# A change to a kernel

A Trainium2 kernel in raw Bass. Each change is traced through the code before it is run; then its result is given, and at the end why.

## The inputs

From the reference program:

~~~python
D_MODEL = 1024
BATCH = 1
SEQ = 1024
DEPTH = 1
DEC_BATCH = 8
DEC_SEQ = 4
PAST_LEN = 4096
PAGE_SIZE = 128
HEAD_DIM = 64
ATT_HEADS = 8
ATT_KV_HEADS = 2
ATT_REP = ATT_HEADS // ATT_KV_HEADS
CMP_BLOCK = 32
CMP_STRIDE = 16
CMP_HIDDEN = 64
SEL_BLOCK = 64
SEL_TOPN = 16
WINDOW = 512
SEL_Q_BLOCK = 64
WIN_Q_BLOCK = 128
N_BUCKETS = 32
MAX_DISTANCE = 128
SSD_HEADS = 8
SSD_HEAD_DIM = 64
SSD_GROUPS = 2
SSD_REP = SSD_HEADS // SSD_GROUPS
SSD_STATE = 64
SSD_CONV = 4
SSD_CHUNK = 128
D_ATT = ATT_HEADS * HEAD_DIM
D_SSD = SSD_HEADS * SSD_HEAD_DIM
D_MIX = D_ATT + D_SSD
D_KV = ATT_KV_HEADS * HEAD_DIM
D_CONV = D_SSD + 2 * SSD_GROUPS * SSD_STATE
D_FF = ((8 * D_MODEL // 3 + 255) // 256) * 256
OFF_KV = D_ATT
OFF_GATE = OFF_KV + 6 * D_KV
OFF_Z = OFF_GATE + 3 * ATT_HEADS
OFF_XBC = OFF_Z + D_SSD
OFF_DT = OFF_XBC + D_CONV
D_IN = OFF_DT + SSD_HEADS
RMS_EPS = 1e-6
SEL_FORCE = 1e30
kernel_name = 'hymba_nsa_ssd_step'
~~~

The reference program's inputs, by name, type and shape:

~~~text
x_prompt: float32 [1, 1024, 1024]
x_sample: float32 [8, 4, 1024]
cache_k_cmp: float32 [1, 320, 128, 2, 64]
cache_v_cmp: float32 [1, 320, 128, 2, 64]
cache_k_sel: float32 [1, 320, 128, 2, 64]
cache_v_sel: float32 [1, 320, 128, 2, 64]
cache_k_win: float32 [1, 8, 512, 2, 64]
cache_v_win: float32 [1, 8, 512, 2, 64]
state_conv: float32 [1, 8, 3, 768]
state_ssm: float32 [1, 8, 8, 64, 64]
page_table: int32 [8, 32]
norm_mix: float32 [1, 1024]
w_in: float32 [1, 1024, 2592]
q_norm: float32 [1, 64]
k_norm: float32 [1, 64]
cmp_pe: float32 [1, 2, 32, 64]
cmp_w1: float32 [1, 2, 32, 64, 64]
cmp_w2: float32 [1, 2, 64, 64]
rel_bias: float32 [32, 8]
conv_w: float32 [1, 4, 768]
conv_b: float32 [1, 768]
dt_bias: float32 [1, 8]
a_log: float32 [1, 8]
d_skip: float32 [1, 8]
ssd_norm: float32 [1, 512]
w_out: float32 [1, 1024, 1024]
norm_ffn: float32 [1, 1024]
w_gate: float32 [1, 1024, 2816]
w_up: float32 [1, 1024, 2816]
w_down: float32 [1, 2816, 1024]
~~~

## The kernel

This version passes the check below. Parts that the changes do not touch are left out, as marked.

~~~python
import math
from collections import deque, namedtuple
from contextlib import ExitStack, contextmanager
import numpy as np
import concourse.bass as bass
from concourse import mybir
from concourse.alu_op_type import AluOpType as ALU
ACT = mybir.ActivationFunctionType
AX = mybir.AxisListType
F32 = mybir.dt.float32
U32 = mybir.dt.uint32
I32 = mybir.dt.int32
P = 128
DM, SEQ, DB, DS, PAST, PAGE = 1024, 1024, 8, 4, 4096, 128
HD, NH, NG, REP = 64, 8, 2, 4
CSTRIDE, CHID, SELB, TOPN, WIN = 16, 64, 64, 15, 512
NBUCK, MAXDIST = 32, 128
DKV = NG * HD
DATT, DSSD, DCONV = NH * HD, 512, 768
# ... lines 20 to 27 left out
NT = SEQ // P
NS = DB * DS
KT = DM // P
TOK = SEQ + NS
PER = 4
B4 = 4
BIASW = 384
F32R = mybir.dt.float32r
HI, LO = 0, 1
TERMS = ((HI, HI), (HI, LO), (LO, HI))
# ... lines 38 to 60 left out
    at, out = 0, []
# ... lines 62 to 87 left out
class Buffers:
    pass
@contextmanager
def stage(nc, names):
    with ExitStack() as ctx:
        found = {}
        nums = []
        for name in names.split():
            count = 1
            if "*" in name:
                name, count = name.split("*")
            sems = [ctx.enter_context(nc.semaphore(f"{name}_{i}")) for i in range(int(count))]
            nums += [x.num for x in sems]
            found[name] = sems[0] if count == 1 else sems
        yield named(**found)
        with nc.Block() as block:
            @block.sync
            def _(sp):
                nums.sort()
                first = 0
                for i in range(1, len(nums) + 1):
                    if i == len(nums) or nums[i] != nums[i - 1] + 1:
                        sp.sem_clear(range(nums[first], nums[i - 1] + 1))
                        first = i
class Chain:
    def __init__(self, engine, sem):
        self.engine, self.sem, self.n = engine, sem, 0
# ... lines 115 to 119 left out
Q_RAW, Q_UNITS = 2, 4
# ... lines 121 to 124 left out
W_RING, X_RING, EV_RING, RAW_RING = 3, 3, 3, 3
PIECE = TOK // 3
CONV, ROWS, ZGATE, NORM, SMALL = "conv", "rows", "z", "norm", "small"
# ... lines 128 to 139 left out
def load_table(sp, m, k, sem):
    g, rp = HEAD_PAIRS[k]
    for p0 in range(0, P, BCOPIES):
# ... lines 143 to 148 stand in the diff
    rows = [P] * NT + [NS]
    blocks = column_blocks()
    kind = [x[0] for x in blocks]
    items = [(b, p) for p in range(3) for b in range(W_RING)] + [(b, p) for b in range(W_RING, len(blocks)) for p in range(3)]
    N = len(items)
# ... lines 154 to 157 left out
    norms = [i for i, (b, p) in enumerate(items) if kind[b] == NORM]
# ... lines 159 to 170 left out
    TA, TB, SUMS, SIDE = m.bank[4], m.bank[5], m.bank[6], m.bank[7]
# ... lines 172 to 174 left out
    raw = a("w_in_raw", [P, RAW_RING, 4, P])
    u = a("u_parts_mix", [P, 2, KT, TOK], F32R)
    wp = a("w_in_parts", [P, W_RING, 2, KT, P], F32R)
    sq = a("squares", [P, 2, PIECE])
    rs = a("head_rstd", [P, 2, PIECE])
    early = Region(nc, m.att_end, m.end)
# ... lines 181 to 186 stand in the diff
    q_gain, k_gain = gains[:, KT:KT + 1], gains[:, KT + 1:KT + 2]
    x_rstd = d_("x_rstd", [P, NT + 1])
    b_ = Region(nc, m.kd_start, m.kd_end)
    x = b_("x_tile", [P, X_RING, DM])
# ... lines 191 to 204 left out
    N_CMP = SEQ // CSTRIDE
# ... lines 206 to 208 left out
    up = z_("second_half", [CHID, 2, NG, N_CMP + 2])
    hid = z_("hidden", [CHID, 2, NG, N_CMP])
# ... lines 211 to 240 left out
    staged_dmas = [16 * sum(1 for y, (b, i) in enumerate(staged) if y % 2 == k and (blocks[b][1], i) != (4, 0)) for k in range(2)]
    n_back = {(b, i): k for k, (b, i) in enumerate([(b, i) for b in backs for i in range(3)])}
    with stage(nc, "x_loaded*3 raw_landed*3 first_landed*3 w_first w_hi w_ready x_root x_scaled x_turned u_whole u_hi u_ready projected taken_a "
                   "taken_v squared summed rooted turned_back copied_back stored*2 stored_v kept consts_in rest_in gains_in gains_turned gains_ready warmed pages_in "
# ... lines 245 to 251 stand in the diff
            if q < 2:
                engine.wait_ge(s.w_first, q + 1)
            else:
                engine.wait_ge(s.w_ready, q - 1)
# ... lines 256 to 279 left out
        with nc.Block() as block:
# ... lines 281 to 386 left out
            def _(pe):
# ... lines 388 to 411 left out
                def head_sums(i):
                    x_ = norms.index(i)
                    pe.wait_ge(s.squared, x_ + 1)
                    if x_ >= 1:
                        pe.wait_ge(s.rooted, x_)
                    else:
                        pe.wait_ge(s.taken_cmp, 2)
                    nc.tensor.matmul(SUMS[:, 0:PIECE], c("head_ones"), sq[:, x_ % 2, :], start=True,
                                     stop=True).then_inc(s.summed, 1)
# ... lines 421 to 440 left out
                def compress(kv):
# ... lines 442 to 449 left out
                    for t in range(CSTRIDE):
                        for g in range(NG):
                            rows_ = slice(64 * g, 64 * g + 64)
                            mm = nc.tensor.matmul((SUMS, SIDE)[g][:, kv * P:kv * P + N_CMP + 2],
# ... lines 454 to 456 left out
                def project_hidden(kv):
                    pe.wait_ge(s.w2_loaded, 32)
                    pe.wait_ge(s.hidden_done, kv + 1)
                    for g in range(NG):
                        at = (2 + kv) * P + g * HD
                        mm = nc.tensor.matmul(SUMS[0:N_CMP, at:at + HD], hid[:, kv, g, :], w2[:, kv, :], start=True, stop=True)
# ... lines 463 to 479 left out
                for i, (b, p) in enumerate(items):
                    if i >= 4:
                        taken(pe, i - 4)
                    for k in range(KT):
                        if i < 3 * W_RING and k % 4 == 0:
                            pe.wait_ge(s.u_ready, 2 * needs_tile[p] + k // 4 + 1)
                        if p == 0 and k % 4 == 0:
                            parted(pe, 2 * b + k // 4)
# ... lines 488 to 493 stand in the diff
                    if i == 5:
# ... lines 495 to 509 left out
                        y.then_inc(s.state_turned, 1)
# ... lines 511 to 518 stand in the diff
                    for kv in range(2):
# ... lines 520 to 527 left out
            def _(act):
# ... lines 529 to 540 left out
                def w_hi(b, half):
# ... lines 542 to 603 left out
                def roots(i):
                    x_ = norms.index(i)
                    act.wait_ge(s.summed, x_ + 1)
                    if x_ >= 2:
                        taken(act, norms[x_ - 2])
                    nc.scalar.activation(rs[:, x_ % 2, :], SUMS[:, 0:PIECE], ACT.Sqrt, scale=1.0 / HD, bias=c("eps")).then_inc(s.rooted, 1)
# ... lines 610 to 661 left out
                for i, (b, p) in enumerate(items):
# ... lines 663 to 672 left out
                            hide(kv)
# ... lines 674 to 683 stand in the diff
                            w_hi(b2, 1)
# ... lines 685 to 691 left out
                    if SOFTPLUS + 2 <= i < SOFTPLUS + 8:
                        b2 = i - SOFTPLUS - 2
# ... lines 694 to 699 stand in the diff
                    width = sum(y[1] for y in blocks[b][2])
                    for half in range(2):
                        q = 2 * b + half
                        pool.wait_ge(s.w_hi, q + 1)
                        low = wp[:, b % W_RING, LO, 4 * half:4 * half + 4, 0:width]
                        if kind[b] == SMALL:
                            low = wp[:, b % W_RING, HI, 4 * half:4 * half + 4, width:2 * width]
                        nc.gpsimd.tensor_tensor(low, raw_of(q)[:, :, 0:width],
                                                wp[:, b % W_RING, HI, 4 * half:4 * half + 4, 0:width].bitcast(F32),
                                                ALU.subtract).then_inc(s.w_ready, 1)
# ... lines 710 to 722 left out
                for b in range(W_RING, len(blocks)):
# ... lines 724 to 729 stand in the diff
                def scale_x(j):
# ... lines 731 to 954 left out
    sb = Region(nc, m.work_end, m.mix_start)
# ... lines 956 to 960 left out
def stage_ssd(nc, io, m):
    c = m.c
    sb = Region(nc, m.qT_start, m.work_end - (RING - EARLY) * HW_ * 4)
# ... lines 964 to 978 left out
    sums = sb("dta_sums", [P, 3, NT, 8])
# ... lines 980 to 991 left out
    rows = [NS] + [P] * NT
# ... lines 993 to 1006 left out
    with stage(nc, "cmp_loaded padded zeroed db_ready sums_ready sums_taken ex_ready s0_turned s0_taken cm_ready cpad_ready diag_ready bm_ready "
# ... lines 1008 to 1010 left out
        with nc.Block() as block:
# ... lines 1012 to 1329 left out
            def _(sp):
# ... lines 1331 to 1334 left out
                for b in range(0, DB, 2):
                    sp.wait_ge(s.out_taken, b + 2)
                    for i in range(4):
# ... lines 1338 to 1360 stand in the diff
    cmp_keys = lambda t: 8 * t + 7
    keys_of = lambda t, branch: (t + 1) * P if branch == 0 else win_tiles(t) * P
    def pt_slot(F):
        x = F % SLOTS_P
# ... lines 1365 to 1390 left out
    for u in range(U + BEHIND):
        for i in range(4):
# ... lines 1393 to 1395 left out
            if len(pending) >= LAG + TOGETHER_P or (u, i) == (U + BEHIND - 1, 3):
                while len(pending) > (LAG if (u, i) != (U + BEHIND - 1, 3) else 0):
                    weighed_at[u, i].append(pending.popleft())
    ends_at = {step: [v for v, f in weighed_at[step] if f == len(fills(v)) - 1] for step in weighed_at}
    burst_end = {v: first_fill[weighed_at[step][-1][0]] + weighed_at[step][-1][1] + 1 for step in ends_at for v in ends_at[step]}
# ... lines 1401 to 1407 stand in the diff
            @block.sync
            def _(sp):
                def gates_by_row():
                    sp.wait_ge(s.gates_out, 16)
                    for b in range(DB):
                        for g in range(NG):
                            src = bass.AP(io.gate_dram.tensor, b * DS * 3 * NH + g * 3 * REP, [[3 * NH, DS], [3, REP], [1, 3]])
                            p0 = (b % B4) * 32 + g * 16
                            sp.dma_start(m.gate_rows[p0:p0 + 16, b // B4, :], src).then_inc(s.gates_in, 16)
                def sample_bias_tables(p0):
                    for q in range(DS):
                        sp.dma_start(m.srow[p0 + q * REP:p0 + (q + 1) * REP, :],
                                     bass.AP(m.bias_dram.tensor, (p0 // 16) % NG * REP * BCOPIES * BIASW + 127 - q,
# ... lines 1421 to 1427 stand in the diff
                        if u == 8 * (k - 1) + 5:
                            sp.wait_ge(s.prepared, 32 * (k - 1))
                            load_table(sp, m, k, s.table_in[k - 2])
# ... lines 1431 to 1438 left out
                sp.wait_ge(s.tables, 16 * 32)
                sp.wait_ge(s.gates_in, 16 * DB * NG)
            @block.tensor
            def _(pe):
# ... lines 1443 to 1449 stand in the diff
                    lo = (t + 1) * P - keys
# ... lines 1451 to 1455 left out
                    for out, k in parts:
                        for part in (HI, LO):
                            mm = nc.tensor.matmul(out, qs[:, u % Q_UNITS, part, i % 2, :], k, start=part == HI, stop=part == LO)
                    mm.then_inc(s.scored, 1)
                def turn(v, f):
                    t, g, rp = units[v]
                    F = first_fill[v] + f
# ... lines 1463 to 1471 left out
                def weigh(v, f):
                    t, g, rp = units[v]
                    F = first_fill[v] + f
                    copied(pe, F)
                    at = v % O_SLOTS * P
                    for k, (br, kt, col, width) in enumerate(fills(v)[f]):
                        x = (m.vc[0:width, g * HD:(g + 1) * HD] if br == CMP else
                             m.v[:, kt, 0 if br == SEL else 1, g * HD:(g + 1) * HD])
                        for r in range(2):
                            mm = nc.tensor.matmul(m.bank[7][64 * r:64 * r + 64, at:at + P], x, pt_slot(F)[0:width, k, r, :],
# ... lines 1482 to 1496 left out
            def copy(engine, v, f):
                F = first_fill[v] + f
# ... lines 1499 to 1509 left out
            def _(act):
                def exps(u, i):
# ... lines 1512 to 1522 left out
                    x.then_inc(s.exp_done, 1)
                for u in range(U + BEHIND):
                    for i in range(4):
# ... lines 1526 to 1529 left out
                        if u < U:
                            exps(u, i)
            @block.gpsimd
# ... lines 1533 to 1553 stand in the diff
                    t, g, rp = units[u]
                    gate = lambda r, br: m.gates[:, t, 3 * head(u, r) + br:3 * head(u, r) + br + 1]
                    pool.wait_ge(s.rated, 2 * u + 1)
# ... lines 1557 to 1559 left out
                    x.then_inc(s.scaled, 1)
                    pool.wait_ge(s.rated, 2 * u + 2)
# ... lines 1562 to 1568 left out
            def _(dve):
                chain = Chain(dve, s.dve_c)
                def prepare(u, i):
# ... lines 1572 to 1574 left out
                    table = m.table[:, k % 2, r, :]
                    keys = keys_of(t, branch)
                    br, ring = (SEL, psel) if branch == 0 else (WINB, pwc)
                    start, at = 1024 * (n % 2), cmp_at(n)
# ... lines 1579 to 1588 stand in the diff
                    if branch == 1:
# ... lines 1590 to 1638 left out
    comp = lambda u, qs=range(8): [("comp", u, q) for q in qs]
# ... lines 1640 to 1642 left out
    weights = lambda hb: [("weights", hb, i) for i in range(10)]
# ... lines 1644 to 1651 left out
    comp = lambda us: [("comp", u, sh, h) for u in us for sh in range(2) for h in range(2)]
# ... lines 1653 to 1667 left out
def sample_attention(nc, io, m, w):
    c = m.c
    order, chunks = sample_order(), sample_chunks()
    at = {fill: f for f, fill in enumerate(order)}
# ... lines 1672 to 1687 left out
    copies_before = [sum(1 for x in ACT_FILLS[:f + 1] if x == ACT_FILLS[f]) for f in range(n_fills)]
# ... lines 1689 to 1695 stand in the diff
            engine.wait_ge(s.used, at[fill] + 1)
        def chunk_here(engine, chunk):
            n = chunk_at[chunk]
            engine.wait_ge(m.ring_landed[n % RING], 16 * (n // RING + 1))
        def ring(chunk):
            return ring_slot(m, chunk_at[chunk])
        with nc.Block() as block:
            @block.sync
            def _(sp):
# ... lines 1705 to 1712 left out
                def store(hb):
                    sp.wait_ge(s.o_ready, hb + 1)
# ... lines 1715 to 1722 stand in the diff
                        sp.dma_start(w.w2[64 * g:64 * g + 64, kv, g * HD:(g + 1) * HD], io.cmp_w2[0, kv, :, :]
# ... lines 1724 to 1726 left out
                for i in range(4):
# ... lines 1728 to 1733 stand in the diff
                load_w_out()
# ... lines 1735 to 1922 left out
            def _(act):
# ... lines 1924 to 1939 left out
                def ssd_scale(j, g):
                    r, tile = (NS, NT) if j == 0 else (P, j - 1)
                    part = m.mix[0:r, tile, DATT + 256 * g:DATT + 256 * (g + 1)]
# ... lines 1943 to 1958 left out
                def raw_scores(hb, j):
# ... lines 1960 to 1964 left out
                    nc.scalar.activation(w.ss[:, DS + j * 512:DS + (j + 1) * 512], m.bank[(j + 1) % 2][:, :],
                                         ACT.Copy).then_inc(s.raw_taken, 1)
                def window_exp(hb):
                    act.wait_ge(s.w_ready, hb + 1)
                    nc.scalar.activation(w.sw[:, :], w.sw[:, :], ACT.Exp, bias=w.nm[:, hb, 1:2],
                                         accum_out=w.sum[:, hb, 1:2]).then_inc(s.w_exp, 1)
                def scores_exp(hb, e):
                    act.wait_ge(s.s_ready, hb + 1)
# ... lines 1973 to 1980 stand in the diff
                            ssd_scale(*scales.pop(0))
# ... lines 1982 to 2001 left out
            def _(dve):
# ... lines 2003 to 2115 left out
                def row_scales(hb):
                    dve.wait_ge(s.w_exp, hb + 1)
                    dve.wait_ge(s.s_exp, 4 * hb + 4)
                    rs, total = w.rs[:, hb, :], w.sum[:, hb, :]
# ... lines 2120 to 2124 left out
                def combine(hb):
                    used(dve, "weights", hb, 9)
                    o = w.os[:, hb, :]
                    chain(nc.vector.tensor_scalar(o, m.bank[6][:, 0:P], m.gate_rows[:, hb, 0:1], None, ALU.mult))
# ... lines 2129 to 2138 stand in the diff
                        group(first_of[f + 4], 0)
                    if f + 3 in first_of and first_of[f + 3] >= 2:
# ... lines 2141 to 2147 left out
                    for hb in range(2):
# ... lines 2149 to 2176 left out
                        if f == at["weights", hb, 9] + 2:
                            combine(hb)
# ... lines 2179 to 2195 stand in the diff
    w.pc = sb("p_cmp_s", [P, 256])
# ... lines 2197 to 2211 stand in the diff
    size = KT // 2 * QUARTER * 4
    place_token_sums(nc, m, m.base_end, m.base_end + 14 * size, m.base_end + 17 * size, m.mix_start)
    m.u1_end = m.base_end + 27 * size
    m.gate_raw = nc.alloc_sbuf_tensor_at("w_gate_raw", [P, KT, 2 * P], F32, offset=m.mix_start + size)
    first = Region(nc, m.mix_start + size + KT * 2 * P * 4, m.end)
    m.first_whole, m.first_wp = {}, {}
    for p in range(len(FIRST)):
# ... lines 2219 to 2227 stand in the diff
    xp = io.x_prompt.rearrange("o (n p) c -> p (o n) c", p=P)
    hp = io.h_dram[0:SEQ, :].rearrange("(n p) c -> p n c", p=P)
    n = NT + 1
# ... lines 2231 to 2237 stand in the diff
            def _(sp):
                def store(j):
                    sp.wait_ge(s.h_ready, 2 * j + 2)
                    sp.dma_start(hp[:, j, :] if j < NT else io.h_dram[SEQ:TOK, :], m.mix[0:rows[j], j, :]
                                 ).then_inc(s.h_early if j < 2 else s.h_stored, 16)
                for j in range(n):
                    if j >= 3:
                        sp.wait_ge(s.h_turned, 2 * (j - 2))
                    sp.dma_start(x[0:rows[j], j % 3, :], xp[:, j, :] if j < NT else
# ... lines 2247 to 2253 stand in the diff
                            sp.dma_start(m.mix[0:NS, NT, g * REP * HD:(g + 1) * REP * HD], rows_of_g).then_inc(s.o_loaded, 16)
# ... lines 2255 to 2258 left out
                sp.wait_ge(s.h_stored, 16 * (n - 4))
# ... lines 2260 to 2265 left out
            def _(act):
                chain = Chain(act, s.act_c)
                def mix_hi(j, halves=range(2)):
                    for h in halves:
                        if j == NT or h == 1:
                            act.wait_ge(s.turned, j + h if j < NT else j + h + 1)
                        if j >= 2:
                            act.wait_ge(s.mixed, 2 * (j - 1))
                        nc.scalar.activation(mT[:, j % 2, HI, 4 * h:4 * h + 4, 0:rows[j]], mixed_T(j, h),
                                             ACT.Copy).then_inc(s.mT_hi, 1)
                def statistics(j):
                    r = rows[j]
                    act.wait_ge(s.h_ready, 2 * j + 2)
# ... lines 2279 to 2290 stand in the diff
                    if j >= 1:
                        i = j - 1
                        statistics(i)
                        for p in {5: range(7)}.get(i, ()):
                            act.wait_ge(s.u_sum, 5)
                            x_hi = m.u[0, PRODUCTS[p], HI]
                            nc.scalar.activation(x_hi[:, :, :], m.u_whole[0, PRODUCTS[p]][:, :, :], ACT.Copy).then_inc(s.u_hi, 1)
                        for p in {NT - 2: range(len(FIRST))}.get(i, ()):
                            act.wait_ge(m.first_sum, sum(q in W_SUMS for q in FIRST[:p + 1]))
                            nc.scalar.activation(m.first_wp[p][:, HI, :, :], first_weights(m, p), ACT.Copy).then_inc(m.first_hi, 1)
            @block.tensor
            def _(pe):
                def turn(src, r, banks, sem, first=0):
                    for k in range(first, KT):
                        i = nc.tensor.transpose(m.bank[banks[k // 4]][:, (k % 4) * P:(k % 4) * P + r],
# ... lines 2306 to 2317 stand in the diff
                    if j >= 1:
                        pe.wait_ge(s.mT_ready, 2 * j)
                    turn(m.mix[0:rows[j], j, :], rows[j], (6, 7), s.turned, 0 if j == NT else 4)
                def turn_h(j):
                    pe.wait_ge(s.h_normed, j + 1)
                    if j >= 1:
# ... lines 2324 to 2349 stand in the diff
                    pe.wait_ge(s.u_split, p + 1)
                    for k in range(KT // 2):
                        for a, b in TERMS:
                            mm = nc.tensor.matmul(m.bank[FIRST_BANKS[i]][:, 0:QUARTER], m.first_wp[p][:, a, k, :], m.u[0, i, b][:, k, :],
                                                  start=(k == 0 and (a, b) == TERMS[0]), stop=(k == KT // 2 - 1 and (a, b) == TERMS[-1]))
                    mm.then_inc(m.first_done, 1)
                turn_h(n - 1)
            @block.gpsimd
            def _(pool):
                def early_sum(i, cols):
# ... lines 2360 to 2369 stand in the diff
                pool.wait_ge(s.u_whole, 2 * NT)
# ... lines 2371 to 2373 left out
            def _(dve):
                def mix_lo(j, halves=range(2)):
                    for h in halves:
                        dve.wait_ge(s.mT_hi, 2 * j + h + 1)
                        nc.vector.tensor_tensor(mT[:, j % 2, LO, 4 * h:4 * h + 4, 0:rows[j]], mixed_T(j, h),
                                                mT[:, j % 2, HI, 4 * h:4 * h + 4, 0:rows[j]].bitcast(F32),
                                                ALU.subtract).then_inc(s.mT_ready, 1)
                def early_sum(i):
                    _, a, b, op = next(u for u in U_SUMS if u[0] == i)
                    cols = slice(0, EARLY_COLS)
# ... lines 2384 to 2400 stand in the diff
                        mix_lo(j + 1)
                    if j >= 1:
                        i = j - 1
                        r = rows[i]
                        dve.wait_ge(s.x_loaded[i % 3], 16 * (i // 3 + 1))
                        for h in range(2):
                            dve.wait_ge(s.mixed, 2 * i + h + 1)
                            part = m.mix[0:r, i, h * 512:(h + 1) * 512]
                            nc.vector.tensor_tensor(part, m.bank[2 * (i % 2) + h][0:r, :],
                                                    x[0:r, i % 3, h * 512:(h + 1) * 512], ALU.add).then_inc(s.h_ready, 1)
# ... lines 2411 to 2453 left out
FT = DFF // P
QUARTER = TOK // 4
# ... lines 2456 to 2461 left out
FIRST, FIRST_BANKS = PRODUCTS[:3], {1: 6, 3: 7, 5: 2}
EARLY_POOL, EARLY_DVE, EARLY_COLS = (4, 7), (1, 3), NT * P - 3 * QUARTER
LATE_SUM_AT = {i: k + 1 for k, i in enumerate((1, 3, 6, 7))}
NC = DM // 2
# ... lines 2466 to 2475 left out
D_BANKS, D_REST_BANKS = (0, 6, 1, 7, 3, 2), (4, 5)
# ... lines 2477 to 2485 left out
    size = kh * QUARTER * 4
# ... lines 2487 to 2492 left out
        for part in (HI, LO):
# ... lines 2494 to 2496 left out
    rest = [(i, part) for i in range(1, 8) for part in (HI, LO) if not (part == LO and i in (2, 5, 6, 7))]
    for k, (i, part) in enumerate(rest):
# ... lines 2499 to 2513 left out
    top = Region(nc, m.first_end, m.end)
    up_raw = top("w_up_raw", [P, KT, 2 * P])
    raw = [m.gate_raw, up_raw]
# ... lines 2517 to 2523 left out
    low = Region(nc, m.base_start, m.base_end)
# ... lines 2525 to 2536 left out
    bank = lambda tg, i: m.bank[banks[tg][i]][:, 0:QUARTER]
# ... lines 2538 to 2830 left out
    g_x, g_lo, g_hi, w_x, w_lo, w_hi = [], [], [], [], [], []
# ... lines 2832 to 2839 left out
    rest = late("rest_parts", [P, FT, 2 * NS], F32R)
# ... lines 2841 to 2870 left out
    top = [("h", 0, q) for q in range(4)]
# ... lines 2872 to 3021 left out
        part, low = d.rest_y[0:NS, c * NC:(c + 1) * NC], d.rest_low[0:NS, :]
# ... lines 3023 to 3055 left out
class Region:
    def __init__(self, nc, start, end):
        self.nc, self.at, self.end = nc, start, end
    def __call__(self, name, shape, dtype=F32):
        size = int(np.prod(shape[1:])) * (2 if dtype == mybir.dt.bfloat16 else 4)
        t = self.nc.alloc_sbuf_tensor_at(name, list(shape), dtype, offset=self.at)
        self.at += -(-size // 32) * 32
        assert self.at <= self.end, (name, self.at, self.end)
        return t
# ... lines 3065 to 3067 left out
        self.bank = [self.psum[:, i * 512:(i + 1) * 512] for i in range(8)]
        start, end = -(-nc.sbuf_base // 32) * 32, nc.sbuf_usable_end // 32 * 32
        self.base_start = start
        sb = Region(nc, start, end)
# ... lines 3072 to 3079 left out
        self.ssdg = sb("ssd_gain", [P, DSSD // P])
# ... lines 3081 to 3088 left out
        self.base_end = sb.at
# ... lines 3090 to 3114 left out
        self.mix_start = end - (NT + 1) * DM * 4
        self.work_end = self.mix_start - 8960
# ... lines 3117 to 3119 left out
    def c(self, name):
        a, b = CONST_COLS[name]
        return self.consts[:, a:b]
# ... lines 3123 to 3129 left out
          nc.semaphore("q_first") as m.q_first, nc.semaphore("o_stored") as m.o_stored, nc.semaphore("ssm_loaded") as m.ssm_loaded,
# ... lines 3131 to 3172 left out
~~~

## The check

Each version is built for the chip and then run in the instruction-level simulator with its race detector on. The run must end, and the outputs must be finite and agree with the reference within bounds. A version can fail by a data race, a semaphore race, a deadlock, NaN or inf, wrong values, a read of memory that it has not written, or a refusal by the build. The simulator fills memory that was never written with NaN and refuses most reads of bytes that still belong to an earlier tile.

## Change 1, to the kernel above

~~~diff
--- before.py
+++ after.py
@@ -143,6 +143,18 @@
         at = (g * REP + 2 * rp) * BCOPIES * BIASW + 127 - p0
         sp.dma_start(m.table[p0:p0 + BCOPIES, k % 2, :, SEQ - 256:SEQ],
                      bass.AP(m.negbias_dram.tensor, at, [[BIASW - 1, BCOPIES], [BCOPIES * BIASW, 2], [1, 256]])).then_inc(sem, 16)
+RING_P, CC, Q_AHEAD = 3, 640, 2
+def place_prompt_attention(nc, m):
+    sb = Region(nc, m.prompt_att_start, m.work_end)
+    w = m.att = Buffers()
+    w.psel = sb("p_sel", [P, RING_P, 2, SEQ])
+    w.pwc = sb("p_win_cmp", [P, RING_P, 2, CC + P])
+    w.qs = sb("q_parts", [P, Q_UNITS, 2, 2, P], F32R)
+    U = NT * NG * 2
+    w.negmax = sb("neg_max", [P, U, 2, 3])
+    w.sums = sb("row_sums", [P, U, 2, 3])
+    w.scale = sb("row_scale", [P, U, 2, 3])
+    return w
 def stage_project(nc, io, m):
     c = m.c
     n = NT + 1
@@ -181,6 +193,7 @@
     m.qd = early("q_twice", [P, Q_RAW, 2, P])
     m.table = early("bias_table", [P, 2, 2, SEQ])
     m.prompt_att_start = early.at
+    att = place_prompt_attention(nc, m)
     d_ = Region(nc, m.sample_end, m.z_start)
     ss = d_("x_stats", [P, 8])
     gains = d_("gains", [P, KT + 2])
@@ -245,7 +258,7 @@
                    "filled bias_mm bias_row bias_stored page_float page_row padded tapped conv_done silu_done "
                    "state_loaded state_turned state_taken tail_kept tail_turned tail_taken tail_stored keys_done keys_hi keys_split small_folded "
                    "w1_loaded w2_loaded pe_loaded pe_put cmp_summed shifted added hidden_done projected_cmp taken_cmp kc_stats "
-                   "kc_root kc_normed kc_turned low_ready log_ready head_decay bias_loaded act_c dve_c") as s:
+                   "kc_root kc_normed kc_turned low_ready log_ready head_decay bias_loaded first_hi act_c dve_c") as s:
         def landed(q):
             return s.first_landed[q] if q < RAW_RING else s.raw_landed[q % RAW_RING]
         def parted(engine, q):
@@ -488,6 +501,8 @@
                         mm = product(i, k)
                         if k == 3 and (i, 0) in turn_at:
                             turn_x(turn_at[i, 0])
+                        if k == 3 and i - 1 in norms:
+                            head_sums(i - 1)
                     mm.then_inc(s.projected, 1)
                     if (i, 1) in turn_at:
                         turn_x(turn_at[i, 1])
@@ -511,8 +526,6 @@
                     if i == last_item[6]:
                         pe.wait_ge(s.page_row, 1)
                         turn_tails()
-                    if i - 1 in norms:
-                        head_sums(i - 1)
                     for b2 in backs:
                         if back_at[b2] <= i < back_at[b2] + 3:
                             turn_back(b2, i - back_at[b2])
@@ -674,10 +687,10 @@
                     if b == FIRST_NORM and p == 0:
                         nc.scalar.activation(st[:, 2:4], st[:, 0:2], ACT.Sqrt, scale=1.0 / HD,
                                              bias=c("eps")[0:N_CMP, :]).then_inc(s.kc_root, 1)
+                    if i - 1 in norms:
+                        roots(i - 1)
                     if kind[b] == NORM:
                         square(i)
-                    if i - 1 in norms:
-                        roots(i - 1)
                     for b2 in range(W_RING, len(blocks)):
                         if last_item[b2 - W_RING] == i:
                             w_hi(b2, 0)
@@ -694,6 +707,7 @@
                         act.wait_ge(s.conv_done, 2 * (b2 + 1))
                         nc.scalar.activation(m.xc[:, b2, :], m.xc[:, b2, :], ACT.Silu).then_inc(s.silu_done, 1)
                 roots(N - 1)
+                nc.scalar.activation(ss[:, 5:6], c("one"), ACT.Exp)
             @block.gpsimd
             def _(pool):
                 def w_lo(b):
@@ -724,6 +738,18 @@
                     if b - W_RING < 6:
                         keep_tail(b - W_RING)
                     w_lo(b)
+                parted(pool, 2 * len(blocks) - 1)
+                pool.wait_ge(s.keys_split, 2 * 2)
+                pool.wait_ge(s.turned_back, len(n_back))
+                nc.gpsimd.memset(m.table[:, :, :, 0:SEQ - 256], 0.0)
+                pool.wait_ge(s.projected, N)
+                nc.gpsimd.memset(att.pwc[:, :, :, CC:CC + P], 0.0)
+                pool.wait_ge(m.q_first, 16 * 4)
+                for u0 in range(Q_AHEAD):
+                    part = att.qs[:, u0 % Q_UNITS, :, :, :]
+                    nc.gpsimd.tensor_copy(part[:, HI, :, :], m.qd[:, u0, :, :]).then_inc(s.first_hi, 1)
+                    pool.wait_ge(s.first_hi, u0 + 1)
+                    nc.gpsimd.tensor_tensor(part[:, LO, :, :], m.qd[:, u0, :, :], part[:, HI, :, :].bitcast(F32), ALU.subtract)
             @block.vector
             def _(dve):
                 chain = Chain(dve, s.dve_c)
@@ -1338,23 +1364,17 @@
                         sp.dma_start(hd(io.s_ssm)[:, b:b + 2, i, :], hout[:, b:b + 2, i % 2, i // 2, :]
                                      ).then_inc(m.ssd_stored, 16)
                 sp.wait_ge(s.cmp_loaded, 16 * 4)
-W_OUT_EARLY, SPLIT_BY_POOL = KT // 2, (1, 3)
+W_SPLIT_EARLY, W_OUT_EARLY = 2, 6
 SUBS = PAGE // CSTRIDE
 CW = CSTRIDE * DKV
 def stage_prompt_attention(nc, io, m):
     c = m.c
     assert SEQ // SELB <= 16
-    sb = Region(nc, m.prompt_att_start, m.work_end)
-    BEHIND, RING_P, CC = 2, 3, 640
-    psel = sb("p_sel", [P, RING_P, 2, SEQ])
-    pwc = sb("p_win_cmp", [P, RING_P, 2, CC + P])
-    SLOTS_P = 10
+    BEHIND, SLOTS_P = 2, 10
     pt = Region(nc, m.work_end, m.mix_start)("p_T", [P, 4, 2, 2, P])
-    qs = sb("q_parts", [P, Q_UNITS, 2, 2, P], F32R)
+    att = m.att
+    psel, pwc, qs, negmax, sums, scale = att.psel, att.pwc, att.qs, att.negmax, att.sums, att.scale
     U = NT * NG * 2
-    negmax = sb("neg_max", [P, U, 2, 3])
-    sums = sb("row_sums", [P, U, 2, 3])
-    scale = sb("row_scale", [P, U, 2, 3])
     qd, units = m.qd, UNITS
     CMP, SEL, WINB = 0, 1, 2
     win_tiles = lambda t: min(t, 4) + 1
@@ -1401,7 +1421,7 @@
     def head(u, r):
         t, g, rp = units[u]
         return g * REP + 2 * rp + r
-    with stage(nc, "gates_out gates_in tables q_loaded*2 q_split zeroed cleared table_in*2 scored prepared exp_done rated scaled turned copied_v copied_a weighted o_taken dve_c pool_c") as s:
+    with stage(nc, "gates_out gates_in tables q_loaded*2 q_split table_in*2 scored prepared exp_done rated scaled turned copied_v copied_a weighted o_taken dve_c pool_c") as s:
         def copied(engine, F):
             engine.wait_ge(s.copied_a if by_act[F] else s.copied_v, copies_before[F])
         with nc.Block() as block:
@@ -1421,7 +1441,8 @@
                                              [[BCOPIES * BIASW, REP], [1, 132]])).then_inc(s.tables, 16)
                 sp.dma_start(io.gate_dram, m.gates[0:NS, NT, :]).then_inc(s.gates_out, 16)
                 for u in range(Q_RAW, U):
-                    sp.wait_ge(s.q_split, u - Q_RAW + 1)
+                    if u - Q_RAW >= Q_AHEAD:
+                        sp.wait_ge(s.q_split, u - Q_RAW + 1 - Q_AHEAD)
                     for half in range(2):
                         double_queries(sp, m, u, half).then_inc(s.q_loaded[u % Q_RAW], 16)
                     for k in range(2, len(HEAD_PAIRS)):
@@ -1443,7 +1464,8 @@
                 def scores(u, i):
                     t, g, rp = units[u]
                     n, branch = 4 * u + i, i // 2
-                    pe.wait_ge(s.q_split, u + 1)
+                    if u >= Q_AHEAD:
+                        pe.wait_ge(s.q_split, u + 1 - Q_AHEAD)
                     if n >= 2:
                         pe.wait_ge(s.prepared, n - 1)
                     keys = keys_of(t, branch)
@@ -1533,21 +1555,14 @@
             def _(pool):
                 chain = Chain(pool, s.pool_c)
                 def split_queries(u):
-                    if u >= Q_RAW:
-                        pool.wait_ge(s.q_loaded[u % Q_RAW], 32 * (u // Q_RAW))
-                    else:
-                        pool.wait_ge(m.q_first, 16 * 4)
+                    pool.wait_ge(s.q_loaded[u % Q_RAW], 32 * (u // Q_RAW))
                     if u >= Q_UNITS:
                         pool.wait_ge(s.scored, 4 * (u - Q_UNITS + 1))
                     raw, part = qd[:, u % Q_RAW, :, :], qs[:, u % Q_UNITS, :, :, :]
                     chain(nc.gpsimd.tensor_copy(part[:, HI, :, :], raw))
                     nc.gpsimd.tensor_tensor(part[:, LO, :, :], raw, part[:, HI, :, :].bitcast(F32),
                                             ALU.subtract).then_inc(s.q_split, 1)
-                split_queries(0)
-                nc.gpsimd.memset(m.table[:, :, :, 0:SEQ - 256], 0.0).then_inc(s.zeroed, 1)
-                nc.gpsimd.memset(pwc[:, :, :, CC:CC + P], 0.0).then_inc(s.cleared, 1)
-                for u in range(1, 3):
-                    split_queries(u)
+                split_queries(2)
                 for u in range(U):
                     if u + 3 < U:
                         split_queries(u + 3)
@@ -1579,10 +1594,6 @@
                     if i == 0:
                         if u >= RING_P:
                             dve.wait_ge(s.turned, first_fill[u - RING_P + 1])
-                        if u == 0:
-                            dve.wait_ge(s.cleared, 1)
-                        if u == 1:
-                            dve.wait_ge(s.zeroed, 1)
                         if k >= 2 and u % 8 == 0:
                             dve.wait_ge(s.table_in[k - 2], 16 * (P // BCOPIES))
                     dve.wait_ge(s.scored, n + 1)
@@ -1689,7 +1700,7 @@
     with stage(nc, "zeroed q_placed turned copied_v copied_a used grouped w2_in win_k_in win_v_in shifted added hidden_done projected "
                    "taken squared k_sums k_rstd k_normed c_scored c_ready c_exp c_weights imp_done masked "
                    "raw_taken s_taken s_ready s_exp w_taken w_ready w_exp "
-                   "o_ready dve_c act_c") as s:
+                   "o_ready w_out_hi dve_c act_c") as s:
         def copied(engine, f):
             engine.wait_ge(s.copied_a if ACT_FILLS[f] else s.copied_v, copies_before[f])
         def used(engine, *fill):
@@ -1715,8 +1726,10 @@
                     sp.dma_start(m.os_dram[hb, :, :], w.os[:, hb, :]).then_inc(m.o_stored, 16)
                 def load_w_out():
                     sp.wait_ge(s.turned, at["comp", 15, 7] + 1)
-                    for k in range(W_OUT_EARLY):
-                        sp.dma_start(m.w_out_raw[:, k, :], io.w_out[0, k * P:(k + 1) * P, :]).then_inc(m.w_out_in[k], 16)
+                    for b in range(B4):
+                        chunk_here(sp, ("values", 1, 1, 1, b))
+                    for k in range(W_SPLIT_EARLY, W_OUT_EARLY):
+                        sp.dma_start(m.w_out_raw[:, k - W_SPLIT_EARLY, :], io.w_out[0, k * P:(k + 1) * P, :]).then_inc(m.w_out_in[k], 16)
                 sp.wait_ge(s.zeroed, 1)
                 for kv in range(2):
                     for g in range(NG):
@@ -1728,6 +1741,8 @@
                     sp.dma_start(by_head_pair(io.p_ssm)[:, 0, i, :], m.hout[:, DB, i % 2, i // 2, :]).then_inc(m.ssd_stored, 16)
                 sp.wait_ge(s.turned, at["win", 0, 3] + 1)
                 sp.dma_start(w.wk[:, :, :], window(io.cache_k_win, 1)).then_inc(s.win_k_in, 16)
+                for k in range(W_SPLIT_EARLY):
+                    sp.dma_start(m.w_out_first[:, k, :], io.w_out[0, k * P:(k + 1) * P, :]).then_inc(m.w_out_in[k], 16)
                 used(sp, "weights", 0, 9)
                 load_values(1)
                 store(0)
@@ -1973,8 +1988,15 @@
                     part = w.ss[:, (DS + 1024 * e if e else 0):DS + 1024 * (e + 1)]
                     nc.scalar.activation(part, part, ACT.Exp, bias=w.nm[:, hb, 2:3],
                                          accum_out=w.sum[:, hb, 2 + e:3 + e]).then_inc(s.s_exp, 1)
+                def w_out_hi(k):
+                    act.wait_ge(m.w_out_in[k], 16)
+                    used(act, "comp", 15, 7)
+                    nc.scalar.activation(m.w_out_first_hi[:, k, :], m.w_out_first[:, k, :], ACT.Copy).then_inc(s.w_out_hi, 1)
                 ssd_roots()
                 for f in range(n_fills):
+                    for k in range(W_SPLIT_EARLY):
+                        if f == at["weights", 1, 4 + 2 * k]:
+                            w_out_hi(k)
                     if ACT_FILLS[f]:
                         copy(act, f)
                         if f >= 16 and scales:
@@ -2129,10 +2151,17 @@
                     chain(nc.vector.scalar_tensor_tensor(o, m.bank[6][:, P:2 * P], w.rs[:, hb, 2:3], o, ALU.mult, ALU.add))
                     nc.vector.scalar_tensor_tensor(o, m.bank[7][:, 0:P], w.rs[:, hb, 1:2], o, ALU.mult,
                                                    ALU.add).then_inc(s.o_ready, 1)
+                def w_out_lo(k):
+                    dve.wait_ge(s.w_out_hi, k + 1)
+                    nc.vector.tensor_tensor(m.w_out_first_lo[:, k, :], m.w_out_first[:, k, :],
+                                            m.w_out_first_hi[:, k, :].bitcast(F32), ALU.subtract)
                 for G in range(2):
                     for h in range(2):
                         group(G, h)
                 for f in range(n_fills + 2):
+                    for k in range(W_SPLIT_EARLY):
+                        if f == at["weights", 1, 5 + 2 * k]:
+                            w_out_lo(k)
                     if f < n_fills and not ACT_FILLS[f]:
                         copy(dve, f)
                     if f + 4 in first_of and first_of[f + 4] >= 2:
@@ -2179,17 +2208,28 @@
 def stage_sample_attention(nc, io, m):
     sb = Region(nc, m.sample_end, m.work_end - RING * HW_ * 4)
     w = Buffers()
-    m.w_out_raw = nc.alloc_sbuf_tensor_at("w_out_raw", [P, KT, DM], F32, offset=sb.at)
+    m.w_out_raw = nc.alloc_sbuf_tensor_at("w_out_raw", [P, KT - W_SPLIT_EARLY, DM], F32, offset=sb.at)
     w.xr = sb("rows_grouped", [P, 2, 2, HW_])
     w.fill = sb("turned", [P, SLOTS, 512])
     w.kraw = sb("kc_s", [P, 2, 1024])
     w.ss = sb("scores_s", [P, PAST + DS])
     w.wk = sb("win_k", [P, B4, 4 * DKV])
+    w.up = sb("second_half_s", [P, 256])
+    w.hid = sb("hidden_s", [P, 256])
+    w.os = sb("out_s", [P, 2, P])
+    w.mask = sb("block_mask", [P, 64])
+    w.top = sb("top", [P, 16])
+    w.nm = sb("neg_max_s", [P, 2, 3])
+    w.pm = sb("part_max_s", [P, 6])
+    w.rs = sb("row_scale_s", [P, 2, 3])
+    m.low_start = sb.at
+    m.w_out_first = sb("w_out_first", [P, W_SPLIT_EARLY, DM])
+    m.w_out_first_lo = nc.alloc_sbuf_tensor_at("w_out_first_lo", [P, W_SPLIT_EARLY, DM], F32R, offset=m.low_start)
+    m.w_out_first_hi = nc.alloc_sbuf_tensor_at("w_out_first_hi", [P, W_SPLIT_EARLY, DM], F32R, offset=m.work_end)
+    m.low_at = sb.at
     w.wv = sb("win_v", [P, B4, 4 * DKV])
     w.vn = sb("new_v", [DS, B4, 2, DKV])
     w.w2 = sb("cmp_w2_both", [P, 2, NG * HD])
-    w.up = sb("second_half_s", [P, 256])
-    w.hid = sb("hidden_s", [P, 256])
     w.kcT = sb("kcT_s", [P, 1024])
     w.vc = sb("vc_s", [P, 2, B4, 2, DKV])
     w.kst = sb("kc_stats_s", [P, 48])
@@ -2197,15 +2237,9 @@
     w.imp = sb("importance", [P, 257])
     w.score = sb("score", [P, SCORES])
     w.left = sb("not_selected", [P, SCORES])
-    w.top = sb("top", [P, 16])
-    w.mask = sb("block_mask", [P, 64])
     w.sw = sb("p_win_s", [P, WIN + DS])
-    w.os = sb("out_s", [P, 2, P])
     w.q = sb("q_by_sequence", [P, 2, B4, 32])
-    w.nm = sb("neg_max_s", [P, 2, 3])
-    w.pm = sb("part_max_s", [P, 6])
     w.sum = sb("row_sums_s", [P, 2, 7])
-    w.rs = sb("row_scale_s", [P, 2, 3])
     sample_attention(nc, io, m, w)
 def stage_finish_mixer(nc, io, m):
     c = m.c
@@ -2219,9 +2253,14 @@
         m.first_whole[p] = nc.alloc_sbuf_tensor_at(f"w_whole_first_{p}", [P, KT // 2, P], F32, offset=first.at + KT // 2 * P * 4)
         m.first_wp[p] = first(f"w_sum_first_{p}", [P, 2, KT // 2, P], F32R)
     m.first_end = first.at
-    low = Region(nc, m.base_end + 17 * size, m.mix_start)
-    raw = m.w_out_raw
-    wo = low("w_out", [P, 2, KT, DM], F32R)
+    assert m.low_start >= m.base_end + 17 * size
+    low = Region(nc, m.low_at, m.work_end)
+    raw = lambda k: m.w_out_raw[:, k - W_SPLIT_EARLY, :]
+    rest = low("w_out", [P, 2, KT - W_SPLIT_EARLY, DM], F32R)
+    def wo(part, k):
+        if k < W_SPLIT_EARLY:
+            return (m.w_out_first_hi, m.w_out_first_lo)[part][:, k, :]
+        return rest[:, part, k - W_SPLIT_EARLY, :]
     mT = low("mixT", [P, 2, 2, KT, P], F32R)
     x = low("x_again", [P, 3, DM])
     ss = nc.alloc_sbuf_tensor_at("ss2", [P, 6], F32, offset=low.at)
@@ -2231,7 +2270,7 @@
     rows = [P] * NT + [NS]
     four = lambda bank, r: bank[:, :].rearrange("p (k q) -> p k q", k=4)[:, :, 0:r]
     mixed_T = lambda j, h: four(m.bank[6 + h] if j == NT or h == 1 else m.mix[:, j, 0:DATT], rows[j])
-    with stage(nc, "o_loaded x_loaded*3 w_hi w_split w_split_pool turned mT_hi mT_ready mixed h_ready h_stored h_normed "
+    with stage(nc, "o_loaded x_loaded*3 w_hi w_split turned mT_hi mT_ready mixed h_ready h_stored h_normed "
                    "h_turned u_whole u_sum u_hi u_split h_root h_rstd act_c h_early") as s:
         with nc.Block() as block:
             @block.sync
@@ -2247,7 +2286,7 @@
                                  io.x_sample.rearrange("b t c -> (b t) c")).then_inc(s.x_loaded[j % 3], 16)
                     if j == 0:
                         for k in range(W_OUT_EARLY, KT):
-                            sp.dma_start(raw[:, k, :], io.w_out[0, k * P:(k + 1) * P, :]).then_inc(m.w_out_in[k], 16)
+                            sp.dma_start(raw(k), io.w_out[0, k * P:(k + 1) * P, :]).then_inc(m.w_out_in[k], 16)
                         sp.wait_ge(m.o_stored, 16 * 2)
                         for g in range(NG):
                             rows_of_g = bass.AP(m.os_dram.tensor, g * (16 * P + HD), [[32 * P, DB], [REP * P, DS], [P, REP], [1, HD]])
@@ -2279,12 +2318,12 @@
                     chain(nc.scalar.activation(x[0:r, j % 3, :], m.mix[0:r, j, :], ACT.Square, accum_out=ss[0:r, 0:1]))
                     nc.scalar.activation(ss[0:r, 2 + j % 2:3 + j % 2], ss[0:r, 0:1], ACT.Sqrt, scale=1.0 / DM,
                                          bias=c("eps")[0:r, :]).then_inc(s.h_root, 1)
-                for k in range(KT):
-                    if k in (0, 2):
-                        mix_hi(0, [k // 2])
+                for k in range(W_SPLIT_EARLY, KT):
+                    if k in (2, 4):
+                        mix_hi(0, [k // 2 - 1])
                     act.wait_ge(m.w_out_in[k], 16)
                     gain = m.ssdg[:, k - 4:k - 3] if k >= 4 else 1.0
-                    nc.scalar.activation(wo[:, HI, k, :], raw[:, k, :], ACT.Copy, scale=gain).then_inc(s.w_hi, 1)
+                    nc.scalar.activation(wo(HI, k), raw(k), ACT.Copy, scale=gain).then_inc(s.w_hi, 1)
                 for j in range(n + 1):
                     if j + 1 < n:
                         mix_hi(j + 1)
@@ -2306,12 +2345,18 @@
                                                 src[:, k * P:(k + 1) * P], c("ident")[0:r, 0:r])
                         if k % 4 == 3:
                             i.then_inc(sem, 1)
-                def w_out_split(k):
-                    by_pool = sum(1 for y in SPLIT_BY_POOL if y <= k)
-                    if k in SPLIT_BY_POOL:
-                        pe.wait_ge(s.w_split_pool, by_pool)
-                    else:
-                        pe.wait_ge(s.w_split, k + 1 - by_pool)
+                def mix_products(j, h, k):
+                    if h == 0 and k % 4 == 0:
+                        pe.wait_ge(s.mT_ready, 2 * j + k // 4 + 1)
+                    if j == 0 and h == 0 and k >= W_SPLIT_EARLY:
+                        pe.wait_ge(s.w_split, k - W_SPLIT_EARLY + 1)
+                    for a, b in TERMS:
+                        mm = nc.tensor.matmul(m.bank[2 * (j % 2) + h][0:rows[j], :], mT[:, j % 2, a, k, 0:rows[j]],
+                                              wo(b, k)[:, h * 512:(h + 1) * 512],
+                                              start=(k == 0 and (a, b) == TERMS[0]),
+                                              stop=(k == KT - 1 and (a, b) == TERMS[-1]))
+                    if k == KT - 1:
+                        mm.then_inc(s.mixed, 1)
                 def turn_mix(j):
                     if j == NT:
                         pe.wait_ge(s.o_loaded, 16 * NG)
@@ -2324,26 +2369,20 @@
                         pe.wait_ge(s.u_whole, 2 * j)
                     turn(x[0:rows[j], j % 3, :], rows[j], (4, 5), s.h_turned)
                 turn_mix(0)
-                for j in range(n):
-                    r = rows[j]
+                for k in range(KT):
+                    for h in range(2):
+                        mix_products(0, h, k)
+                    if k == 4:
+                        turn_mix(1)
+                for j in range(1, n):
                     if j + 1 < n:
                         turn_mix(j + 1)
                     if j >= 2:
                         pe.wait_ge(s.h_ready, 2 * (j - 1))
                     for h in range(2):
                         for k in range(KT):
-                            if h == 0 and k % 4 == 0:
-                                pe.wait_ge(s.mT_ready, 2 * j + k // 4 + 1)
-                            if j == 0 and h == 0:
-                                w_out_split(k)
-                            for a, b in TERMS:
-                                mm = nc.tensor.matmul(m.bank[2 * (j % 2) + h][0:r, :], mT[:, j % 2, a, k, 0:r],
-                                                      wo[:, b, k, h * 512:(h + 1) * 512],
-                                                      start=(k == 0 and (a, b) == TERMS[0]),
-                                                      stop=(k == KT - 1 and (a, b) == TERMS[-1]))
-                        mm.then_inc(s.mixed, 1)
-                    if j >= 1:
-                        turn_h(j - 1)
+                            mix_products(j, h, k)
+                    turn_h(j - 1)
                 pe.wait_ge(s.h_ready, 2 * NT)
                 for p, i in enumerate(FIRST):
                     pe.wait_ge(m.first_split, p + 1)
@@ -2360,10 +2399,6 @@
                     _, a, b, op = next(u for u in U_SUMS if u[0] == i)
                     nc.gpsimd.tensor_tensor(m.u_whole[1, i][:, :, cols], m.u_whole[1, a][:, :, cols], m.u_whole[1, b][:, :, cols],
                                             op).then_inc(m.early_sum, 1)
-                for k in SPLIT_BY_POOL:
-                    pool.wait_ge(s.w_hi, k + 1)
-                    nc.gpsimd.tensor_tensor(wo[:, LO, k, :], raw[:, k, :], wo[:, HI, k, :].bitcast(F32),
-                                            ALU.subtract).then_inc(s.w_split_pool, 1)
                 pool.wait_ge(s.u_whole, 2 * (NT - 1))
                 pool.wait_ge(s.mixed, 2 * n)
                 early_sum(EARLY_POOL[0], slice(0, QUARTER))
@@ -2384,17 +2419,17 @@
                     dve.wait_ge(s.u_whole, 2 * NT)
                     nc.vector.tensor_tensor(m.u_whole[1, i][:, :, cols], m.u_whole[1, a][:, :, cols], m.u_whole[1, b][:, :, cols],
                                             op).then_inc(m.early_sum_dve, 1)
-                for k in range(KT):
-                    if k in (0, 2):
-                        mix_lo(0, [k // 2])
-                    if k in SPLIT_BY_POOL:
-                        continue
-                    dve.wait_ge(s.w_hi, k + 1)
+                for k in range(W_SPLIT_EARLY, KT):
+                    if k in (2, 4):
+                        mix_lo(0, [k // 2 - 1])
+                    dve.wait_ge(s.w_hi, k - W_SPLIT_EARLY + 1)
+                    if k == W_SPLIT_EARLY:
+                        dve.wait_ge(m.o_stored, 16 * 2)
                     if k < 4:
-                        x_ = nc.vector.tensor_tensor(wo[:, LO, k, :], raw[:, k, :], wo[:, HI, k, :].bitcast(F32), ALU.subtract)
+                        x_ = nc.vector.tensor_tensor(wo(LO, k), raw(k), wo(HI, k).bitcast(F32), ALU.subtract)
                     else:
-                        x_ = nc.vector.scalar_tensor_tensor(wo[:, LO, k, :], raw[:, k, :], m.ssdg[:, k - 4:k - 3],
-                                                            wo[:, HI, k, :].bitcast(F32), ALU.mult, ALU.subtract)
+                        x_ = nc.vector.scalar_tensor_tensor(wo(LO, k), raw(k), m.ssdg[:, k - 4:k - 3],
+                                                            wo(HI, k).bitcast(F32), ALU.mult, ALU.subtract)
                     x_.then_inc(s.w_split, 1)
                 for j in range(n + 1):
                     if j + 1 < n:
~~~

### Trace

1. The hunks in order.
- `place_prompt_attention` is added. It puts psel, pwc, qs, negmax, sums and scale at `m.prompt_att_start`, bounded by `m.work_end`, and is now called in `stage_project`.
- `first_hi` joins the project semaphores.
- PE `head_sums(i - 1)` moves from after product i to after its k == 3 matmul (bank 6, sq, `squared`, `rooted`).
- ACT runs `roots(i - 1)` before `square(i)`. A closing Exp writes `ss[:, 5:6]`.
- Pool's project tail zeroes table and pwc and splits queries 0 and 1.
- Prompt attention loses `zeroed` and `cleared`, and `q_split` is re-based by 2.
- Sample attention loads w_out rows 0 and 1 into `w_out_first` and splits them. Rows 2 to 5 go to `w_out_raw[0..3]`. Small buffers are reordered.
- The finish stage uses `wo(part, k)`, drops Pool's splits, interleaves tile 0's two halves over banks 0 and 1, and adds a DVE wait on `o_stored`.

2. Can the earlier `head_sums` block? At item i it waits for `squared` of norm i-1. ACT issues `square(i-1)` in its iteration i-1, which needs item i-1's product, already issued. For x_ >= 1 it waits `rooted` x_. With consecutive norms i-2 and i-1, `roots(i-2)` is ACT iteration i-1, which needs `head_sums(i-2)`, issued inside item i-1. ACT iteration i then waits `summed`, produced at k == 3 of item i, and only afterwards takes `square(i)`. No edge points backward.

3. Does the interruption spoil an accumulation? The sums go to `SUMS`, bank 6, with their own start and stop. Products used other banks even while `turn_x` was interleaved at the same k == 3. The Trainium skill's PSUM page confines `first_mm` clearing to the output's bank and quadrants, so the open product keeps its bits. For x_ == 0, `taken_cmp` 2 is required. The old call stood before the visible `for kv in range(2):` of the same item, so if that loop holds the compression, its issue precedes item i. The exact issue items are left out.

4. Pool's tail. `parted(pool, 2*len(blocks)-1)` waits `w_ready` at 2*len-2. w_lo gives two increments per block; block 0 goes by `w_first`, leaving 2*(len-1). Equal. `keys_split` 4, `turned_back` len(n_back) and `projected` N are totals of other engines. `q_first` 64 is the wait that prompt attention held before, and its SP loop starts at u = 2, so those four copies are issued earlier. The exact issue is left out.

5. Is the split legal and ordered? For u0 = 0, HI is written with `first_hi` 1, Pool waits 1, and LO reads HI. For u0 = 1 the wait is 2. All operands are SBUF, which GpSimd may touch. The table memset covers columns 0:768 while `load_table` writes 768:1024, so they are disjoint. Whether pwc, qs or the table lie under live project buffers depends on left-out bases. `projected` N orders pwc and qs after all product reads of u and wp. sq and rs stay in use after it, and their addresses cannot be formed.

6. LO and the memsets carry no increment. Their consumers are in later blocks: `stage` clears its semaphores in a separate `nc.Block()` after the work, so block ends must join the engines. Exp reads `c("one")` into an 8-column tile, so column 5 exists. The definition of "one" is left out.

7. Re-based `q_split`. Pool's first increment is `split_queries(2)`: q_loaded[0] >= 32, filled by SP's u = 2 iteration. SP u = 2 and 3 do not wait; slots 0 and 1 were split in the previous block. SP u = 4 waits 1, that is split 2; u = 5 waits 2, split 3. PE u = 2 waits 1 and u = 31 waits 30, which equals 32 - 2 increments. u = 0 and 1 read data from the earlier block. Splitting u = 4 waits `scored` 4, that is unit 0. The removed DVE waits on cleared and zeroed are covered by the same block end.

8. Sample loads. SP loads `w_out_first` after the win 0 3 wait, with no new wait. Its bytes are a separate `sb` slice of 8192 per partition, apart from w's other buffers. `m.hout` may still be under store; its address is left out. `load_w_out` keeps its `turned` wait and writes slots 0 to 3, 16384 bytes, the same span as before. The chunk waits come after SP's `load_values(1)`. A cycle would need a values chunk to depend on a later SP action; only store(1) seems left, and it needs those values anyway.

9. Sample splits. ACT at weights 1,4 waits `w_out_in[0]`, copies HI at `m.work_end`, and increments to 1. DVE at weights 1,5 waits 1 and subtracts. At 1,6 and 1,7 row 1 follows. The indices fit range(10). LO shares `low_start` with the raw rows: is that in-place write harmful? The DVE skill page's trouble is partial overlap in 2-port modes. Here the overlap is exact, and `tensor_tensor` has no 2-port mode. ACT's raw read is finished by `w_out_hi`. HI takes 8192 of the 8960 bytes before `mix_start`.

10. Finish counts. ACT's w_hi starts at k = 2, so k = 2 gives 1 and k = 7 gives 6. DVE waits k-1 and increments `w_split` to 6; PE waits k-1. Raw 6 and 7 land in slots 4 and 5, up to 24576 bytes. w.os starts beyond kraw 8192, ss 16400, wk 8192 and up/hid 2048, already 34832 bytes, so the still-running os store is not hit. Token sums below 17*size may hit os, but they follow h_ready, hence DVE's `o_stored` wait.

11. PE tile 0. k = 0 waits mT_ready 1; k = 2 waits w_split 1; k = 4 waits mT_ready 2 and w_split 3. DVE does mix_lo half 1 before split k = 4, after ACT's half 1, which needs `turned` 1 from `turn_mix(0)`. `turn_mix(1)` at k = 4 wants mT_ready 2, already met, and writes bank 7 only (first = 4). ACT's `mix_hi(1)` gets turned 2. Banks 0 and 1 are separate groups, each started once and closed at k = 7, with `mixed` 1 and 2. j = 1 issues `turn_mix(2)`, which waits mT_ready 4; DVE's `mix_lo(1)` supplies it. j = 8 turns nothing and calls `turn_h(7)`; `turn_h(n - 1)` follows later as before.

12. Do the later u writes hit live w_out? Bytes 17s to 27s span 42240. From low_start (asserted >= 17s), first plus rest span 8192 + 49152 = 57344, so mT and x start beyond 27s. The visible pool sums wait `mixed` 2*n. The new low area lies inside the old one's bound `mix_start`, and rest, mT and x total 77824 bytes. The upper limits cannot be added from the printed lines.

13. No printed line yields a fault. The riskiest access is Pool's early write of pwc and qs under project buffers; `pool.wait_ge(s.projected, N)` and the `q_first` wait close what can be seen. If something fails, an overlap with in-flight project buffers or hout, a data race, is likeliest. The forecast is a pass.

Verdict before the run: it passes the check (chance of passing: 75 in 100).

### Result

The version passed the check.

## Why change 1 passed

A near version failed with a data race:

~~~text
RaceCondition: Single-core race (core 0)
WRITE(w_out_13639) without proper synchronization with prior op READ(out_s_9411) that updates o_stored to 32, but this WRITE only waited on o_stored >= 16. The prior op is SDMA packets on HWDGE queue of SP (qSPDynamicHW) engines 0,1,2,3,4,5,6,7,8,9,10,11,12,13,14,15 (#306 on engine 0).
Prior Instruction I-9456 :  SP DMACopy wait:S[o_ready_0]>=2 out=[dt.float32@o_by_row_set+16384:[[128, 128], [1, 128]]] in=[dt.float32@out_s_9411_set+128:[[256, 128], [1, 128]]] queue=qSPDynamicHW mode=Copy oob_is_err=True cce_op=AluOpType.bypass single_packet=False ant_dge_precooked=True  update:S[o_stored]+=16
[cut]
~~~

From that version to this one:

~~~diff
--- before.py
+++ after.py
@@ -2215,9 +2215,20 @@
     w.ss = sb("scores_s", [P, PAST + DS])
     w.wk = sb("win_k", [P, B4, 4 * DKV])
+    w.up = sb("second_half_s", [P, 256])
+    w.hid = sb("hidden_s", [P, 256])
+    w.os = sb("out_s", [P, 2, P])
+    w.mask = sb("block_mask", [P, 64])
+    w.top = sb("top", [P, 16])
+    w.nm = sb("neg_max_s", [P, 2, 3])
+    w.pm = sb("part_max_s", [P, 6])
+    w.rs = sb("row_scale_s", [P, 2, 3])
+    m.low_start = sb.at
+    m.w_out_first = sb("w_out_first", [P, W_SPLIT_EARLY, DM])
+    m.w_out_first_lo = nc.alloc_sbuf_tensor_at("w_out_first_lo", [P, W_SPLIT_EARLY, DM], F32R, offset=m.low_start)
+    m.w_out_first_hi = nc.alloc_sbuf_tensor_at("w_out_first_hi", [P, W_SPLIT_EARLY, DM], F32R, offset=m.work_end)
+    m.low_at = sb.at
     w.wv = sb("win_v", [P, B4, 4 * DKV])
     w.vn = sb("new_v", [DS, B4, 2, DKV])
     w.w2 = sb("cmp_w2_both", [P, 2, NG * HD])
-    w.up = sb("second_half_s", [P, 256])
-    w.hid = sb("hidden_s", [P, 256])
     w.kcT = sb("kcT_s", [P, 1024])
     w.vc = sb("vc_s", [P, 2, B4, 2, DKV])
@@ -2227,18 +2238,7 @@
     w.score = sb("score", [P, SCORES])
     w.left = sb("not_selected", [P, SCORES])
-    w.top = sb("top", [P, 16])
-    w.mask = sb("block_mask", [P, 64])
     w.sw = sb("p_win_s", [P, WIN + DS])
-    w.os = sb("out_s", [P, 2, P])
     w.q = sb("q_by_sequence", [P, 2, B4, 32])
-    w.nm = sb("neg_max_s", [P, 2, 3])
-    w.pm = sb("part_max_s", [P, 6])
     w.sum = sb("row_sums_s", [P, 2, 7])
-    w.rs = sb("row_scale_s", [P, 2, 3])
-    at = sb.at
-    m.w_out_first = sb("w_out_first", [P, W_SPLIT_EARLY, DM])
-    m.w_out_first_lo = nc.alloc_sbuf_tensor_at("w_out_first_lo", [P, W_SPLIT_EARLY, DM], F32R, offset=at)
-    m.w_out_first_hi = nc.alloc_sbuf_tensor_at("w_out_first_hi", [P, W_SPLIT_EARLY, DM], F32R, offset=m.work_end)
-    m.low_end = m.work_end
     sample_attention(nc, io, m, w)
 def stage_finish_mixer(nc, io, m):
@@ -2254,5 +2254,6 @@
         m.first_wp[p] = first(f"w_sum_first_{p}", [P, 2, KT // 2, P], F32R)
     m.first_end = first.at
-    low = Region(nc, m.base_end + 17 * size, m.low_end)
+    assert m.low_start >= m.base_end + 17 * size
+    low = Region(nc, m.low_at, m.work_end)
     raw = lambda k: m.w_out_raw[:, k - W_SPLIT_EARLY, :]
     rest = low("w_out", [P, 2, KT - W_SPLIT_EARLY, DM], F32R)
@@ -2423,4 +2424,6 @@
                         mix_lo(0, [k // 2 - 1])
                     dve.wait_ge(s.w_hi, k - W_SPLIT_EARLY + 1)
+                    if k == W_SPLIT_EARLY:
+                        dve.wait_ge(m.o_stored, 16 * 2)
                     if k < 4:
                         x_ = nc.vector.tensor_tensor(wo(LO, k), raw(k), wo(HI, k).bitcast(F32), ALU.subtract)
~~~

The easiest place to break was the last store of `w.os`, which can still be reading when the finish stage starts writing `w_out`. In the near version `w.os` was allocated late, and `low` began at `m.base_end + 17 * size`, across sample buffers. The message names that pair: a WRITE to `w_out_13639` that had waited only for `o_stored` 16, against I-9456, the store of sequence half 1, which reads `out_s` and raises it to 32. The part of the message shown does not name the writing engine.

Here `w.os` is allocated before `m.low_start`, and `low` begins at `m.low_at`, after `w_out_first`. The region only grows, so `rest`, `mT` and `x` lie above `w.os`. That placement covers ACT's HI writes, which wait for `m.w_out_in[k]` and not for `o_stored`.

`dve.wait_ge(m.o_stored, 16 * 2)` orders the DVE's splits, and what depends on them, after both stores. It likely serves the token sums, which may cover `w.os`; the addresses are not printed. Either guard alone: not run.

The rule is the message's, for this pair: an engine's write over the bytes that the store reads waits for the DMA's full count, here 32. The DMA page supports it.

On a chip. No chip run of this version is shown, and a pass in the simulator leaves that open.

The trace in hindsight. Step 10 came nearest to the deciding point: it put `w.os` beyond the 24576 bytes of six raw slots and closed later token sums with the `o_stored` wait. The recount agrees: at least 34832 bytes lie before `w.os`, from `kraw`, `ss`, `wk`, `up` and `hid` alone and without padding; 77824 for `rest`, `mT` and `x`; 42240 for ten sizes; waits 1 to 30 on `q_split`. Step 10 did not set `rest` itself against `w.os`, the pair in the near message, and step 13 ranked Pool's early pwc and qs writes as riskiest instead. Steps 3, 4, 5, 8 and 12 rested partly on left-out lines; step 6 inferred the join at a block's end. The pass settles, for the simulator, the doubts on project buffers, `m.hout` and the upper limits.

To carry over. When a later stage's buffers are laid over an earlier stage's, check each source of a store still in flight: either it lies outside the new region, or every engine writing there is ordered after the store's full semaphore count.
